# A change to a kernel

A Trainium2 kernel in Tile. Each change is traced through the code before it is run; then its result is given, and at the end why.

## The inputs

From the reference program:

~~~python
D_MODEL = 1024
BATCH = 1
SEQ = 256
DEPTH = 2
CONV_WIDTH = D_MODEL
CONV_TAPS = 3
RWKV_HEAD_DIM = 64
RWKV_WIDTH = D_MODEL
RWKV_HEADS = RWKV_WIDTH // RWKV_HEAD_DIM
RWKV_DECAY_LORA = max(32, int(round(1.8 * D_MODEL ** 0.5 / 32)) * 32)
RWKV_AAA_LORA = max(32, int(round(1.8 * D_MODEL ** 0.5 / 32)) * 32)
RWKV_MV_LORA = max(32, int(round(1.3 * D_MODEL ** 0.5 / 32)) * 32)
RWKV_GATE_LORA = max(32, int(round(0.6 * D_MODEL ** 0.8 / 32)) * 32)
RWKV_GN_EPS = 1e-5 * RWKV_HEAD_DIM
RWKV_COLS = 3 * RWKV_WIDTH + RWKV_DECAY_LORA + RWKV_AAA_LORA + RWKV_GATE_LORA
DILATED_GROUPS = ((128, 1), (512, 4), (2048, 16))
N_DIL_GROUPS = len(DILATED_GROUPS)
ATTN_HEADS_PER_GROUP = 8
ATTN_HEAD_DIM = 64
ATTN_WIDTH = N_DIL_GROUPS * ATTN_HEADS_PER_GROUP * ATTN_HEAD_DIM
ATTN_OUT_WIDTH = ATTN_HEADS_PER_GROUP * ATTN_HEAD_DIM
ATTN_BLOCK = 128
ROT_DIM = ATTN_HEAD_DIM // 4
ROPE_THETA = 500000.0
N_EXPERTS = 16
N_EXPERT_GROUPS = 4
TOP_K = 2
LN_EPS = 1e-5
~~~

The reference program's inputs, by name, type and shape:

~~~text
x: float32 [1, 256, 1024]
positions: int32 [1, 256]
ln_in_g: float32 [1024]
ln_in_b: float32 [1024]
w_in: float32 [2, 1024, 14112]
conv_w: float32 [2, 3, 1024]
rwkv_mu: float32 [2, 3360]
rwkv_w0: float32 [2, 1024]
rwkv_w2: float32 [2, 64, 1024]
rwkv_a0: float32 [2, 1024]
rwkv_a2: float32 [2, 64, 1024]
rwkv_g2: float32 [2, 160, 1024]
rwkv_v0: float32 [1, 1024]
rwkv_v1: float32 [1, 1024, 32]
rwkv_v2: float32 [1, 32, 1024]
rwkv_k_k: float32 [2, 1024]
rwkv_k_a: float32 [2, 1024]
rwkv_r_k: float32 [2, 16, 64]
rwkv_lnx_g: float32 [2, 1024]
rwkv_lnx_b: float32 [2, 1024]
p_a: float32 [2, 1024, 1024]
p_b: float32 [2, 1024, 1024]
p_c: float32 [2, 512, 1024]
w_o: float32 [2, 1024, 1024]
ln1_g: float32 [2, 1024]
ln1_b: float32 [2, 1024]
w_router: float32 [1024, 16]
router_bias: float32 [16]
w_gate: float32 [2, 16, 1024, 512]
w_up: float32 [2, 16, 1024, 512]
w_down: float32 [2, 16, 512, 1024]
ln2_g: float32 [2, 1024]
ln2_b: float32 [2, 1024]
~~~

## The kernel

This version passes the check below. Parts that the changes do not touch are left out, as marked.

~~~python
import math
import numpy as np
import concourse.bass as bass
import concourse.tile as tile
from concourse import mybir
F32 = mybir.dt.float32
F32R = mybir.dt.float32r
I32 = mybir.dt.int32
AF = mybir.ActivationFunctionType
ALU = mybir.AluOpType
AX = mybir.AxisListType
PSUM = bass.MemoryType.PSUM
D = 1024
S = 256
DEPTH = 2
KC = D // 128
NE = 16
CAP = 64
ALPHA = (2 * DEPTH) ** 0.25
LN_EPS = 1e-5
GN_EPS = 1e-5 * 64
C_DECAY = math.exp(-0.5)
GROUPS = ((128, 1), (512, 4), (2048, 16))
NEG = -1e30
FAR = 10000.0
O_GATE, O_CONV, O_RWKV, O_ATTN = 0, 3072, 6144, 9504
def _cm(v):
    return np.ascontiguousarray(v.reshape(-1, 128).T)
# ... lines 29 to 69 left out
_PCOLS = [("mu_r", 8), ("mu_k", 8), ("mu_v", 8), ("mu_l", 3), ("k_a", 8), ("w0", 8), ("a0", 8), ("v0", 8), ("k_k", 8),
          ("r_k", 8), ("lnx_g", 8), ("lnx_b", 8), ("conv", 24), ("lx_g", 8), ("lx_b", 8), ("l1_g", 8), ("l1_b", 8)]
_POFF = {}
# ... lines 73 to 76 left out
NPC = _n
NDV = _POFF["k_k"]
NPAR = 2 * NPC + KC * NE + NE
STAGES = [[(name, j) for stages in o for name, js in [stages.split()] for j in map(int, js)] for o in (
# ... lines 81 to 84 left out
    def wave(j):
        return [("w_in", O_RWKV + i * 1024 + 256 * j, 0) for i in range(3)]
    def attn(hh):
        return [("w_in", O_ATTN + i * 1536 + g * 512 + hh * 256, int(i == 2)) for g in range(3) for i in range(3)]
    def under(name, j):
        i = 0 if name == "p_a" else 2
        return [("w_in", O_GATE + i * 1024 + 256 * j, 0), (name, 256 * j, 1 if name == "p_c" else 0)]
# ... lines 92 to 103 left out
def _layout(inp):
# ... lines 105 to 128 left out
    arr["cst"], arr["cstm"] = _constants()[1]
    def tiles(w, c, rows):
        k = w.shape[0] // 128
        t = w[:, c:c + 256].reshape(k, 128, 256).transpose(1, 0, 2)
        if rows:
            return [t[:, o:o + 4].reshape(128, 1024) for o in range(0, k, 4)]
        return [t[:, :, o:o + 128].reshape(128, 1024) for o in (0, 128)]
# ... lines 136 to 141 left out
        src = {n: f[n][l] for n in ("p_a", "p_b", "p_c", "w_o")}
# ... lines 143 to 176 left out
N4, N2, NG, NP, NZ, NSM, NSS, AHEAD, AHEAD_E, SPLIT, NM, NT = 31, 19, 6, 2, 1, 12, 2, 5, 41, 2, 15, 16
AH = 4
LAG = ((0, 3, 1, 0, 1, 5, 0, 0, 0, 0, 1, 0), (1, 3, 0, 0, 0, 5, 1, 0, 2, 3, 1, 2))
class Net:
    def __init__(self, tc, ap, out, dbg=None):
        self.tc, self.nc, self.ap, self.out, self.dbg = tc, tc.nc, ap, out, dbg
        self.n = 0
    def _t(self, tag, bufs, shape, dt, name, pool=None):
        self.n += 1
        return (pool or self.sb).tile(list(shape), dt, tag=tag, bufs=bufs, name=f"{name}_{self.n}")
    def pair(self, shape, name, dt=F32):
        return [self.t4(shape, name, dt) for _ in range(2)]
    def t4(self, shape, name, dt=F32):
        return self._t("t4", N4, shape, dt, name)
    def t2(self, shape, name, dt=F32):
        return self._t("t2", N2, shape, dt, name, self.wk)
    def tg(self, shape, name, dt=F32):
        return self._t("tg", NG, shape, dt, name)
    def tp(self, shape, name):
        return self._t("tp", NP, shape, F32, name, self.wk)
    def tz(self, shape, name):
        return self._t("tz", NZ, shape, F32, name, self.wk)
    def sm(self, shape, name, dt=F32):
        return self._t("sm", NSM, shape, dt, name)
    def bank(self, name):
        self.n += 1
        return self.ps.tile([128, 512], F32, tag="b", bufs=8, name=f"{name}_{self.n}")
    def show(self, name, ap):
        if self.dbg is not None and name in self.dbg:
            for i in range(2):
                self.nc.sync.dma_start(self.dbg[name][:, i, :], ap[i])
    def c(self, name):
        i, o, w = self.coff[name]
        if i:
            return self.cstm[:, o:o + w]
        return self.cst[:, o - 128:o - 128 + w] if o else self.ident
    def pcol(self, t, l, name, j=0, w=1):
        o = l * (NDV if t is self.dv else NPC) + _POFF[name] + j
        return t[:, o:o + w]
    def rsqrt(self, v, name, tag="sm"):
        nc = self.nc
        n = v.shape[1]
        y = self._t(tag, 4 if tag == "nr" else NSM, [128, n], F32, name + "y")
        t = self.sm([128, n], name + "t")
        nc.vector.tensor_scalar(y.bitcast(I32), v.bitcast(I32), -0.5, 1597463007.0, op0=ALU.mult, op1=ALU.add)
# ... lines 222 to 229 left out
    def norm_params(self, i):
        g = self.t4([128, D], "ng")
        b = self.t4([128, D], "nb")
        n = self.ap["norms"]
        self.nc.sync.dma_start(g, n[2 * i:2 * i + 1, :].to_broadcast([128, D]))
        self.nc.sync.dma_start(b, n[2 * i + 1:2 * i + 2, :].to_broadcast([128, D]))
        return g, b
    def norm_scale(self, st, early=None):
# ... lines 238 to 242 left out
        nc.vector.tensor_scalar(v, mv[:, :, 1], LN_EPS, None, op0=ALU.add)
        if early is not None:
            early(mv)
        r = self.rsqrt(v, "ln", "nr")
        nm = self._t("nr", 4, [128, 2], F32, "nm")
        nc.vector.scalar_tensor_tensor(nm, mv[:, :, 0], -1.0, r, op0=ALU.mult, op1=ALU.mult)
        return r, nm, mv
    def to_cm(self, src):
        for pr in range(KC // 2):
            ps = self.bank("tr")
            for cc in range(2):
                for i in range(2):
                    self.nc.tensor.transpose(ps[:, cc * 256 + i * 128:cc * 256 + i * 128 + 128],
                                             src[i][:, (2 * pr + cc) * 128:(2 * pr + cc) * 128 + 128], self.c("ident"))
            yield pr, ps.rearrange("p (c t) -> p c t", c=2)
    def hilo(self, hi, lo, src, eng=None):
        r = self.nc.scalar.copy(hi, src)
        (eng or self.nc.vector).tensor_tensor(lo, src, hi.bitcast(F32), op=ALU.subtract)
        return r
    def warm(self, t, n=1):
        w = min(t.shape[1], 256)
        for _ in range(n):
            self.tc.keep_in_program_order(self.nc.tensor.matmul(self.wb[:, 0:256].rearrange("p (a b) -> p a b", b=w), self.c("ident"),
                                                                t[:, 0:w].unsqueeze(1).to_broadcast([128, 256 // w, w]), start=True, stop=True))
    def load(self, i):
        s, _, parts = self.plan[i]
        if self.mo is not None and not parts and len(self.inmo) < NM and (self.ahead < AHEAD_E or len(self.inmo) * NT <= self.int4 * NM):
            t = self._t("mo", NM, [128, s.shape[1]], F32, "mo", self.mo)
            self.inmo.add(i)
        else:
            t = self.t4([128, s.shape[1]], "raw")
            self.int4 += 1
        self.nc.sync.dma_start(t, s)
        self.loaded[i] = t
    def load_ahead(self, i, n):
        for j in range(i, min(n + self.ahead, len(self.plan))):
            if j not in self.loaded and (j < n + AHEAD or not self.plan[j][2]):
                self.load(j)
    def raw(self, i):
        self.load_ahead(i, i + 1)
        if self.mo is not None and self.ahead == AHEAD:
            j = next(j for j in range(i, len(self.plan)) if not self.plan[j][2])
            while j in self.loaded:
                j += 1
            if len(self.inmo) < NM:
                self.load(j)
        t = self.loaded[i].rearrange("p (k n) -> p k n", k=self.plan[i][1])
        self.loaded[i] = None
        if i in self.inmo:
            self.inmo.remove(i)
        else:
            self.int4 -= 1
        return t
    def next_raw(self):
        self.asked += 1
        return self.raw(self.asked - 1)
    def open_pool(self, name):
        p = self.tc.tile_pool(name=name, bufs=1)
        return p, p.__enter__()
    def split_ahead(self, eng=None, n=SPLIT + 1):
        r = []
        i = self.asked
        while i < len(self.plan) and not self.plan[i][2]:
            i += 1
        while len(self.pre) < n and i + len(self.pre) < len(self.plan) and self.plan[i + len(self.pre)][2]:
            w = self.raw(i + len(self.pre))
            hi = self.t4(w.shape, "wh", F32R)
            lo = self.t4(w.shape, "wl", F32R)
            r.append(self.hilo(hi, lo, w, eng))
            self.pre.append((hi, lo))
        return r
    def next_parts(self):
        self.split_ahead()
        self.asked += 1
        return self.pre.pop(0)
    def mm3(self, out, lh, ll, rh, rl, first, last):
        nc = self.nc
        nc.tensor.matmul(out, lh, rh, start=first, stop=False)
        nc.tensor.matmul(out, lh, rl, start=False, stop=False)
        nc.tensor.matmul(out, ll, rh, start=False, stop=last)
    def dense_w(self, x, tiles=((0, 128), (0, 128))):
        xh, xl = x
        ps = self.bank("dw")
        for c in range(2):
            if len(tiles[c]) == 0:
                continue
            o, m = tiles[c]
            if o == 0:
                wh, wl = self.next_parts()
            k = wh.shape[1]
            for kk in range(k):
                self.mm3(ps[:m, c * 256:c * 256 + 256], wh[:, kk, o:o + m], wl[:, kk, o:o + m],
                         xh[kk // 4][:, kk % 4, :], xl[kk // 4][:, kk % 4, :], kk == 0, kk == k - 1)
                if kk % 4 == 3:
                    self.pump()
        return ps
    def dense_t(self, x):
        xh, xl = x
        ps = [self.bank("dt") for _ in range(2)]
        for hf in range(2):
            wh, wl = self.next_parts()
            for i in range(2):
                t = slice(128 * i, 128 * i + 128)
                for kk in range(4):
                    self.mm3(ps[i][:, 0:256], xh[hf][:, kk, t], xl[hf][:, kk, t], wh[:, kk, :], wl[:, kk, :],
                             hf + kk == 0, hf + kk == 4)
                self.pump()
        return ps
    def pump(self):
        for g in list(self.chains):
            try:
                next(g)
            except StopIteration:
                self.chains.remove(g)
    def drain_attention(self):
        while any(g.__name__ == "attention" for g in self.chains):
            self.pump()
    def drain(self):
        while self.chains:
            self.pump()
    def shift(self, ps, l, mu, j, dst, m=128, nch=2):
        nc = self.nc
        for c in range(nch):
            z = ps[:m, c * 256:c * 256 + 256]
            d = dst[:m, c, :]
            nc.scalar.activation(d, z, AF.Identity, scale=self.pcol(self.dv, l, mu, j + c)[:m])
            nc.vector.scalar_tensor_tensor(d[:, 1:], z[:, 0:255], self.pcol(self.par, l, mu, j + c)[:m], d[:, 1:],
                                           op0=ALU.mult, op1=ALU.add)
    def sig(self, t):
        self.nc.vector.tensor_scalar(t, t, 0.5, 0.5, op0=ALU.mult, op1=ALU.add)
    def wave(self, l, w, r, k, v, lo, low, vf, yb):
# ... lines 374 to 377 left out
        xh, xl, xg, xs, xv = low
# ... lines 379 to 390 left out
        for _ in range(LAG[l][0]):
# ... lines 392 to 414 left out
        P = self.tp([128, 8, 65], "P")
        nc.gpsimd.memset(P[:, :, 0:1], 1.0)
        nc.scalar.activation(P[:, :, 1:65], cum, AF.Exp, scale=-C_DECAY)
        nc.scalar.activation(cum, cum, AF.Exp, scale=C_DECAY)
# ... lines 419 to 443 left out
        kk = self.t2([128, 2, 256], "kk")
# ... lines 445 to 462 left out
        def ch(t):
            return t.rearrange("p j (c2 par t) -> p (j c2) par t", par=2, t=64)
# ... lines 465 to 475 left out
        PC = self.sm([128, 2, 4, 2], "PC")
# ... lines 477 to 495 left out
        UV = [self.t2([128, 2, 2, 2, 64], f"UV{p}") for p in range(2)]
# ... lines 497 to 502 left out
        for _ in range(LAG[l][1]):
            yield
        Z = self.tz([128, 2, 2, 4, 128], "Z")
# ... lines 506 to 522 left out
        XE = self.t2([128, 2, 8, 32], "XE")
        X, E = XE[:, 0], XE[:, 1]
        Zx = Z.rearrange("p q j (c2 par) t -> p (q j c2) (par t)", par=2)
        def strict(u, a, b):
            o = (1 - u) * 128 + u * 64
            return Zx[64 * u + a:64 * u + a + 32, :, o + b:o + b + 32]
        TF = self.t2([128, 8, 64], "TF")
        nv = n2.rearrange("p q j c -> p (q j c)")
        def scaled(d, u, a, b):
            h = slice(64 * u + a, 64 * u + a + 32)
            nc.vector.tensor_tensor(d[h], strict(u, a, b), nv[h].unsqueeze(2).to_broadcast([32, 8, 32]), op=ALU.mult)
# ... lines 534 to 544 left out
        for _ in range(LAG[l][2]):
            yield
        TT = self.t2([128, 2, 8, 32], "TT")
        T, Tt = TT[:, 0], TT[:, 1]
        WW = self.t2([128, 2, 8, 32], "W")
        lev = self.c("lev")
        def bc(a):
            return a.unsqueeze(1).to_broadcast([128, 8, 32])
        def flat(a):
            return a.rearrange("p i t -> p (i t)")
        def below(lv):
            nc.vector.tensor_tensor(E, X, bc(lev[:, 32 * lv:32 * lv + 32]), op=ALU.mult)
        def prod(lhs, rhs, name):
            b = self.bank(name)
            for i in range(8):
                for h in range(4):
                    hs = slice(32 * h, 32 * h + 32)
                    nc.tensor.matmul(b[hs, i * 32:i * 32 + 32], lhs[hs, i, :], rhs[hs, i, :], start=True, stop=True, tile_position=(32 * h, 32 * h))
            return b[:, 0:256].rearrange("p (i t) -> p i t", t=32)
# ... lines 564 to 571 left out
        for lv in range(1, 5):
            W = WW[:, lv % 2]
# ... lines 574 to 593 left out
        W = WW[:, 1]
# ... lines 595 to 611 left out
        for _ in range(LAG[l][3]):
# ... lines 613 to 616 left out
        for c in range(4):
# ... lines 618 to 628 left out
            G = self.t2([128, 2, 64], "G")
# ... lines 630 to 665 left out
        for _ in range(LAG[l][4]):
            yield
        y8 = y.rearrange("p a b c t -> p (a b c) t")
        sm = self.sm([128, 8], "gs")
        nc.vector.tensor_reduce(sm, y8, axis=AX.X, op=ALU.add)
        nc.vector.tensor_scalar(sm, sm, -1.0 / 64, None, op0=ALU.mult)
        nc.vector.tensor_tensor(y8, y8, sm.unsqueeze(2).to_broadcast([128, 8, 64]), op=ALU.add)
# ... lines 673 to 679 left out
        nc.vector.tensor_tensor(y8, y8, rs.unsqueeze(2).to_broadcast([128, 8, 64]), op=ALU.mult)
        for _ in range(LAG[l][5]):
# ... lines 682 to 694 left out
    def router_tables(self):
        nc = self.nc
        self.gw, self.gsum = [], []
        for l in range(DEPTH):
            gw = self.const.tile([128, KC, NE], F32, name=f"gw{l}")
# ... lines 700 to 708 left out
            gsum = self.const.tile([128, 2, NE], F32, name=f"gsum{l}")
# ... lines 710 to 712 left out
    def rope_tables(self):
# ... lines 714 to 728 left out
        self.sin = self.const.tile([128, S], F32, name="sin")
        self.cos = self.const.tile([128, S], F32, name="cos")
        nc.scalar.activation(self.sin, a, AF.Sin)
        nc.scalar.activation(m, a, AF.Sin, scale=0.5)
        nc.vector.tensor_tensor(m, m, m, op=ALU.mult)
        nc.vector.tensor_scalar(self.cos, m, -2.0, 1.0, op0=ALU.mult, op1=ALU.add)
    def attention(self, l, hh, g, q, k, v, st, yc):
        nc = self.nc
        for _ in range(LAG[l][6]):
            yield
        T = []
# ... lines 740 to 750 left out
        for _ in range(LAG[l][7]):
# ... lines 752 to 755 left out
        mx = self.sm([128, 2, 2, 2], "mx")
# ... lines 757 to 774 left out
        for _ in range(LAG[l][8]):
            yield
        nm = self.sm([128, 8], "nmx")
# ... lines 778 to 793 left out
        for _ in range(LAG[l][9]):
# ... lines 795 to 808 left out
        for _ in range(LAG[l][10]):
# ... lines 810 to 828 left out
        def bc(a):
            return a.unsqueeze(2).to_broadcast([128, 8, 64])
        if g == 0:
            acc = self.t2([128, 8, 64], "acc")
            nc.vector.tensor_copy(acc, ov)
            st.append((acc, den, nm))
        else:
            dn = self.sm([128, 8], "dn")
            nc.vector.tensor_tensor(dn, den0, al, op=ALU.mult)
            nc.vector.tensor_tensor(den, dn, den, op=ALU.add)
            nc.vector.tensor_tensor(acc, acc, bc(al), op=ALU.mult)
            nc.vector.tensor_tensor(acc, acc, ov, op=ALU.add)
            st.append((acc, den, nm))
        yield
        if g == 2:
# ... lines 844 to 857 left out
            bv = b.rearrange("p (c t) -> p c t", c=2)
            self.hilo(hi[0][:, 2 * hh:2 * hh + 2, :], lo[0][:, 2 * hh:2 * hh + 2, :], bv)
            yield
    def mixer(self, l, h, vf):
        nc = self.nc
        self.ahead = AHEAD
        wk, self.wk = self.open_pool(f"wk{l}")
        self.cstm = self._t("tm", 1, self.ap["cstm"].shape, F32, "cstm", self.wk)
        src, (r, nm, mv) = h
        self.wb = self.bank("warm")
        self.warm(self.ident, 0)
        self.warm(mv.rearrange("p i n -> p (i n)"), 0 if l else 4)
        self.warm(nm, 0 if l else 4)
        h = self.pair([128, D], "h")
        for hf in range(2):
            o = slice(512 * hf, 512 * hf + 512)
            nc.scalar.activation(h[0][:, o], src[0][hf], AF.Identity, bias=nm[:, 0:1], scale=r[:, 0:1])
            nc.vector.tensor_scalar(h[1][:, o], src[1][hf], r[:, 1:2], nm[:, 1:2], op0=ALU.mult, op1=ALU.add)
        first = self.split_ahead(nc.gpsimd) if l == 0 else None
        x = (self.pair([128, 4, S], "xh", F32R), self.pair([128, 4, S], "xl", F32R))
        import contextlib
        with self.tc.issue_after(first[0].ins) if l == 0 else contextlib.nullcontext():
            for pr, ps in self.to_cm(h):
                o = slice(2 * pr % 4, 2 * pr % 4 + 2)
                t = self.t2([128, 2, 256], "xc")
                for c in range(2):
                    g, b = self.pcol(self.par, l, "lx_g", 2 * pr + c), self.pcol(self.par, l, "lx_b", 2 * pr + c)
                    if c:
                        nc.vector.tensor_scalar(t[:, c, :], ps[:, c, :], g, b, op0=ALU.mult, op1=ALU.add)
                    else:
                        nc.scalar.activation(t[:, c, :], ps[:, c, :], AF.Identity, bias=b, scale=g)
                self.hilo(x[0][pr // 2][:, o, :], x[1][pr // 2][:, o, :], t)
        self.warm(nm, 0 if l else 4)
        lA = self.t2([128, 2, 256], "lA")
        ps = self.dense_w(x, ((0, 128), (0, 128)))
        pt = self.dense_w(x, ((0, 64 if l else 32), ()))
        xh = self.t2([128, 2, 256], "xrh", F32R)
        xg = self.t2([128, 2, 256], "xg", F32R)
        xs = self.t2([128, 2, 256], "xs", F32R)
        xl, xs = xs[:, 0, :], xs[:, 1, :]
        xv = self._t("tv", 1, [128, 256], F32R, "xv", self.wk) if l else None
        def lows():
            for i in range(2):
                self.shift(ps[:, i * 256:i * 256 + 256], l, "mu_l", i, lA[:, i:i + 1, :], 128, 1)
            xt = self.t2([128, 2, 256], "xt")
            nc.gpsimd.memset(xt, 0.0)
            self.shift(pt, l, "mu_l", 2, xt[:, 0:1, :], 32, 1)
            yield
            xr = self.t2([128, 2, 256], "xr")
            nc.scalar.activation(xr[0:64, 0, :], lA[0:64, 0, :], AF.Tanh)
            nc.scalar.activation(lA[:, 1, :], lA[:, 1, :], AF.Tanh, scale=0.5)
            nc.scalar.activation(xt[0:32, 0, :], xt[0:32, 0, :], AF.Tanh, scale=0.5)
            nc.vector.tensor_copy(xr[0:64, 1, :], lA[64:128, 0, :])
            nc.vector.tensor_copy(xr[64:128, 1, :], lA[64:128, 0, :])
# ... lines 912 to 918 left out
            nc.scalar.copy(xh, xr)
            nc.scalar.copy(xg[:, 0, :], lA[:, 1, :])
            for i in (32, 64):
                nc.vector.tensor_copy(xt[i:i + 32], xt[0:32])
            yield
            for i in range(2):
                o = slice(64 * i, 64 * i + 64)
                nc.vector.tensor_tensor(xl[o], xr[o, i], xh[o, i].bitcast(F32), op=ALU.subtract)
            nc.vector.tensor_tensor(xg[:, 1, :], lA[:, 1, :], xg[:, 0, :].bitcast(F32), op=ALU.subtract)
            for i, t in enumerate((xs, xv)[:l + 1]):
                nc.scalar.copy(t, xt[:, i, :])
            yield
            for i, t in enumerate((xs, xv)[:l + 1]):
                nc.vector.tensor_tensor(t[64:96], xt[64:96, i, :], t[64:96].bitcast(F32), op=ALU.subtract)
        self.chains.append(lows())
        low = xh, xl, xg, xs, xv
        self.tc.keep_in_program_order(nc.sync.dma_start(self.cstm, self.ap["cstm"]))
        yb = self.pair([128, 4, S], "yb")
        def wave(w):
            lo = self.t4([128, 4, 256], "lo")
# ... lines 939 to 969 left out
        def two(ps):
            return ps.rearrange("p (c t) -> p c t", c=2)
        def gate():
            ps = self.dense_w(x)
            t = self.tg([128, 2, 256], "gate")
            nc.scalar.activation(t, two(ps), AF.Tanh, scale=0.5)
            return t
        def under(t, ps, m):
            nc.vector.scalar_tensor_tensor(t, t, 1.0, two(ps), op0=ALU.add, op1=ALU.mult)
            if m is not None:
                nc.vector.tensor_tensor(t, m, t, op=ALU.add)
            return t
# ... lines 982 to 1003 left out
        for n, (what, j) in enumerate(STAGES[l]):
# ... lines 1005 to 1015 left out
            elif what == "attn":
                if not yc:
                    yc = ([self.t4([128, 4, 256], "ych", F32R)], [self.t4([128, 4, 256], "ycl", F32R)])
                attn(j, yc)
            else:
                if what == "p_c":
                    self.drain_attention()
                t = gate()
                m[j] = under(t, self.dense_w(ya) if what == "p_a" else self.dense_w(yc, ((0, 128), (128, 128))), m[j])
        gb = [gate() for _ in range(4)]
        self.drain()
        ybs = (self.pair([128, 4, S], "ybh", F32R), self.pair([128, 4, S], "ybl", F32R))
        for i in range(2):
            self.hilo(ybs[0][i], ybs[1][i], yb[i])
        wk.__exit__(None, None, None)
        mo, self.mo = self.open_pool(f"mo{l}")
        self.mo_pool = mo
        mm = (self.pair([128, 4, S], "mh", F32R), self.pair([128, 4, S], "ml", F32R))
        h = self.pair([128, D], "h")
        for i in range(2):
            nc.sync.dma_start(h[i], self.hsave[l, i])
        g, b = self.norm_params(2 * l)
        for j in range(4):
            o = slice(2 * j % 4, 2 * j % 4 + 2)
            mh, ml = mm[0][j // 2][:, o, :], mm[1][j // 2][:, o, :]
            t = under(gb[j], self.dense_w(ybs), m[j])
            nc.scalar.activation(mh, t, AF.Copy, scale=0.5)
            nc.vector.scalar_tensor_tensor(ml, t, 0.5, mh.bitcast(F32), op0=ALU.mult, op1=ALU.subtract)
            if j < 2:
# ... lines 1045 to 1049 left out
        def block(j, ps):
# ... lines 1051 to 1056 left out
            for cc in range(2):
                for i in range(2):
                    nc.tensor.transpose(b[:, cc * 256 + i * 128:cc * 256 + i * 128 + 128],
                                        h[i][:, (2 * j + cc) * 128:(2 * j + cc) * 128 + 128], self.c("ident"))
            hc = self.tg([128, 2, 256], "hc")
            nc.scalar.copy(hc.rearrange("p a b -> p (a b)"), b)
            self.last_hc = hc.rearrange("p a b -> p (a b)")
# ... lines 1064 to 1070 left out
        self.drain()
        self.wb = self.bank("warm")
        self.warm(self.last_hc, 4)
        lg = self.sm([128, 2, NE], "lg")
        def centred(mv):
            for i in range(2):
                nc.vector.scalar_tensor_tensor(lg[:, i, :], gsum[:, 0, :], mv[:, i, 0:1], lb[i][:, 0:NE], op0=ALU.mult, op1=ALU.subtract)
        r, nm, _ = self.norm_scale(st, centred)
        for i in range(2):
            nc.vector.scalar_tensor_tensor(lg[:, i, :], lg[:, i, :], r[:, i:i + 1], gsum[:, 1, :], op0=ALU.mult, op1=ALU.subtract)
        return h, r, nm, lg
    def moe(self, l, u, r, nm, lg):
        nc = self.nc
        self.ahead = AHEAD_E
        nc.scalar.activation(u[0], u[0], AF.Identity, bias=nm[:, 0:1], scale=r[:, 0:1])
        nc.gpsimd.tensor_scalar(u[1], u[1], r[:, 1:2], nm[:, 1:2], op0=ALU.mult, op1=ALU.add)
        self.load_ahead(self.asked, self.asked)
        def s16(n):
            return self.sm([128, 2, NE], n)
        def s2(n):
            return self.sm([128, 2], n)
        def b16(a):
            return a.unsqueeze(2).to_broadcast([128, 2, NE])
        V = nc.vector
        self.warm(lg.rearrange("p i e -> p (i e)"), 1)
        mx = s2("mx")
        V.tensor_reduce(mx, lg, axis=AX.X, op=ALU.min)
        sm = s2("sm")
        ex = s16("ex")
        for i in range(2):
            nc.scalar.activation(ex[:, i, :], lg[:, i, :], AF.Exp, bias=mx[:, i:i + 1], scale=-1.0, accum_out=sm[:, i:i + 1])
        sel = s16("sel")
        for i in range(2):
            V.scalar_tensor_tensor(sel[:, i, :], self.rbias, sm[:, i:i + 1], ex[:, i, :], op0=ALU.mult, op1=ALU.add)
        def before(a, n, name):
            d = self._t("sq", 2, [128, n, 4, 4], F32, name)
            V.tensor_tensor(d, a.unsqueeze(2).to_broadcast([128, n, 4, 4]), a.unsqueeze(3).to_broadcast([128, n, 4, 4]), op=ALU.subtract)
            d16 = d.rearrange("p n a b -> p n (a b)")
            V.tensor_tensor(d16, d16, self.c("before").unsqueeze(1).to_broadcast([128, n, 16]), op=ALU.is_gt)
            c = self.sm([128, n, 4], name)
            V.tensor_reduce(c, d, axis=AX.X, op=ALU.add)
            return c
        self.warm(sel.rearrange("p i e -> p (i e)"), 1)
        sv = sel.rearrange("p i (g e) -> p (i g) e", e=4)
        ce = before(sv, 8, "ce")
        self.warm(ce.rearrange("p i e -> p (i e)"), 1)
        t = self.sm([128, 8, 4], "two")
        V.scalar_tensor_tensor(t, ce, 1.5, sv, op0=ALU.is_lt, op1=ALU.mult)
        self.warm(t.rearrange("p i e -> p (i e)"), 1)
        gs = self.sm([128, 2, 4], "gs")
        V.tensor_reduce(gs.rearrange("p i g -> p (i g)"), t, axis=AX.X, op=ALU.add)
        cg = before(gs, 2, "cg").rearrange("p i g -> p (i g)").unsqueeze(2).to_broadcast([128, 8, 4])
        mask = s16("mask")
        mv = mask.rearrange("p i (g e) -> p (i g) e", e=4)
        V.scalar_tensor_tensor(mv, cg, 4.0, ce, op0=ALU.mult, op1=ALU.add)
        V.tensor_scalar(mv, mv, 1.5, None, op0=ALU.is_lt)
        rb = self.bank("rk")
        m32 = mask.rearrange("p i e -> p (i e)")
        nc.tensor.matmul(rb[:, 0:2 * NE], self.c("tri"), m32, start=True, stop=False)
        nc.tensor.matmul(rb[:, NE:2 * NE], self.c("ones"), mask[:, 0, :], start=False, stop=True)
        rr = s16("rr")
        V.scalar_tensor_tensor(rr, mask, -FAR, rb[:, 0:2 * NE].rearrange("p (i e) -> p i e", i=2), op0=ALU.mult, op1=ALU.add)
        io = self.c("place").unsqueeze(1).to_broadcast([128, 4, 64])
        def places(g):
            o = self.tg([128, 2, 4, 64], "O", F32R)
            e = slice(4 * g, 4 * g + 4)
            for i in range(2):
                V.tensor_tensor(o[:, i], io, rr[:, i, e].unsqueeze(2).to_broadcast([128, 4, 64]), op=ALU.is_equal)
            return o
        self.warm(rr.rearrange("p i e -> p (i e)"), 0)
        nxt = places(0)
        comb = s16("comb")
        V.tensor_tensor(comb, ex, mask, op=ALU.mult)
        V.tensor_reduce(sm, comb, axis=AX.X, op=ALU.add)
        V.reciprocal(sm, sm)
        V.tensor_scalar(sm, sm, 0.5, None, op0=ALU.mult)
        V.tensor_tensor(comb, comb, b16(sm), op=ALU.mult)
        cb = self.bank("cn")
        nc.tensor.matmul(cb[:, 0:2 * NE], self.c("ones"), m32, start=True, stop=True)
        ct = self.sm([128, NE], "ct")
        V.tensor_copy(ct, cb[:, 0:NE])
        V.tensor_tensor(ct, ct, cb[:, NE:2 * NE], op=ALU.add)
        cnt = self.sm([128, 1], "cnt")
        V.tensor_reduce(cnt, ct, axis=AX.X, op=ALU.max)
        cnti = self.sm([128, 1], "cnti", I32)
        V.tensor_copy(cnti, cnt)
        pick = self.pick
        for i in range(2):
            wh, wl = (pick[:, (1 - i) * (128 + 2 * NE) + NE * j:(1 - i) * (128 + 2 * NE) + NE * j + NE] for j in range(2))
            self.hilo(wh, wl, comb[:, i, :])
        over = s16("over")
        V.scalar_tensor_tensor(over, rr, CAP - FAR, comb, op0=ALU.is_ge, op1=ALU.mult)
        acc = [[self.bank("acc") for _ in range(2)] for _ in range(2)]
        def gather(O, xg, k):
            b = self.bank("g")
            for kk in range(2):
                parts = [(t[i], i) for t in (us or (u,)) for i in range(2)]
                for n, (t, i) in enumerate(parts):
                    o = O[:, i].rearrange("p e t -> p (e t)")
                    nc.tensor.matmul(b[:, kk * 256:kk * 256 + 256], t[:, (k + kk) * 128:(k + kk) * 128 + 128],
                                     o if us else o.bitcast(F32), start=(n == 0), stop=(n == len(parts) - 1))
            for kk in range(2):
                d = xg[k // 4][:, (k + kk) % 4, :, :].rearrange("p a t -> p (a t)")
                sc, bi = self.pcol(self.par, l, "l1_g", k + kk), self.pcol(self.par, l, "l1_b", k + kk)
                if kk:
                    V.tensor_scalar(d, b[:, 256:512], sc, bi, op0=ALU.mult, op1=ALU.add)
                else:
                    nc.scalar.activation(d, b[:, 0:256], AF.Identity, bias=bi, scale=sc)
        def rows(O, p, pp, ot, cs):
            n = 2 * NE
            b = self.bank("ot")
            for i in range(2):
                o = O[:, i, 2 * pp:2 * pp + 2, :].rearrange("p e t -> p (e t)")
                nc.tensor.matmul(b[:, 128 * i:128 * i + 128 + n], o, pick[:, n * (1 - i):n * (1 - i) + 128 + n], start=(i == 0), stop=(i == 1), skip_group_check=True)
            V.tensor_copy(ot[:, pp, :].rearrange("p (a t) -> p a t", a=2), b[:, 0:256 + 2 * n].rearrange("p (a t) -> p a t", a=2)[:, :, 0:128])
            for e in range(2):
                h = slice(64 * e, 64 * e + 64)
                w = b[h, 128:128 + n].rearrange("p (a e) -> p e a", a=2)[:, 2 * p + 2 * pp + e, :]
                V.tensor_reduce(cs[h, pp:pp + 1], w, axis=AX.X, op=ALU.add)
        def back(p, hf, ot, yy):
            for i in range(2):
                for y in yy:
                    nc.tensor.matmul(acc[i][hf], ot[:, p % 2, i * 128:i * 128 + 128], y, start=(p == 0 and y is yy[0]),
                                     stop=(p == NE // 2 - 1 and y is yy[1]))
        st = self.sm([128, 2, 2, 6], "st")
        def stats(hf):
            for i in range(2):
                V.bn_stats(st[:, i, hf, :], acc[i][hf])
        us = None
        xg = self.pair([128, 4, 2, 128], "xg")
        for k in range(0, AH, 2):
            gather(nxt, xg, k)
        late = None
        def alpha(hf):
            for part in us:
                for i in range(2):
                    nc.tensor.matmul(acc[i][hf], pick[:, 2 * NE:2 * NE + 128], part[i][:, hf * 512:hf * 512 + 512], start=False, stop=False)
        for p in range(NE // 2):
            if p == NE // 2 - 1:
                most = nc.values_load(cnti[0:1, 0:1], min_val=0, max_val=S)
                for i in range(2):
                    nc.scalar.activation(us[0][i], u[i], AF.Copy, scale=ALPHA)
                    V.scalar_tensor_tensor(us[1][i], u[i], ALPHA, us[0][i].bitcast(F32), op0=ALU.mult, op1=ALU.subtract)
            gu = [self.bank("gu") for _ in range(2)]
            for what in range(2):
                b = gu[what]
                for k in range(KC):
                    if k % 2 == 0:
                        raw = [self.next_raw() for _ in range(2)]
                        if p == 0 and what == 0 and k + AH < KC:
                            gather(nxt, xg, k + AH)
                        elif p == 0 and what == 0 and us is None:
                            us = (self.pair([128, D], "uh", F32R), self.pair([128, D], "ul", F32R))
                            for i in range(2):
                                self.hilo(us[0][i], us[1][i], u[i])
                    if what and k == 4 and p % 2 == 0:
                        rows(nxt, p, 1, ot, cs)
                        if p + 2 < NE // 2:
                            nxt, xn = places(p // 2 + 1), self.pair([128, 4, 2, 128], "xg")
                    for e in range(2):
                        nc.tensor.matmul(b[64 * e:64 * e + 64, :], xg[k // 4][:, k % 4, p % 2, 64 * e:64 * e + 64], raw[e][:, k % 2, :],
                                         start=(k == 0), stop=(k == KC - 1))
                if what == 0:
                    if late is not None:
                        back(*late)
                    if p % 2 == 0:
                        ot, cs = self.tg([128, 2, 256], "OT", F32R), self.sm([128, 2], "cs")
                        rows(nxt, p, 0, ot, cs)
            if p == NE // 2 - 2:
                for i in range(2):
                    for n, op in zip(gb, (ALU.mult, ALU.add)):
                        nc.gpsimd.tensor_tensor(u[i], u[i], n, op=op)
            t = self.tg([128, 512], "th")
            nc.scalar.activation(t, gu[0], AF.Tanh, scale=0.5)
            V.scalar_tensor_tensor(t, t, 1.0, gu[0], op0=ALU.add, op1=ALU.mult)
            V.tensor_tensor(t, t, gu[1], op=ALU.mult)
            more = p + 2 - p % 2 < NE // 2
            if more:
                gather(nxt, xn, p % 2 * 4)
            elif p == NE // 2 - 1:
                alpha(0)
            b = self.bank("ht")
            for k in range(4):
                nc.tensor.transpose(b[:, k * 128:k * 128 + 128], t[:, k * 128:k * 128 + 128], self.c("ident"))
            ht = self.tg([128, 4, 128], "hT")
            nc.scalar.copy(ht.rearrange("p a b -> p (a b)"), b)
            if more:
                gather(nxt, xn, p % 2 * 4 + 2)
            if p == NE // 2 - 1:
                alpha(1)
            if p == NE // 2 - 3:
                gb = self.norm_params(1 + 2 * l)
            yy = []
            for hf in range(2):
                b = self.bank("db")
                for k in range(4):
                    if k % 2 == 0:
                        raw = [self.next_raw() for _ in range(2)]
                    if p == NE // 2 - 1 and hf and k == 2:
                        back(p, 0, ot, yy[0])
                        stats(0)
                        self.mo = None
                        self.split_ahead(n=2)
                    for e in range(2):
                        nc.tensor.matmul(b[64 * e:64 * e + 64, :], ht[:, k, 64 * e:64 * e + 64], raw[e][:, k % 2, :],
                                         start=(k == 0), stop=(k == 3))
                yh, yl = self.tg([128, 512], "yh", F32R), self.tg([128, 512], "yl", F32R)
                w = cs[:, p % 2:p % 2 + 1]
                last = nc.scalar.activation(yh, b, AF.Copy, scale=w)
                V.scalar_tensor_tensor(yl, b, w, yh.bitcast(F32), op0=ALU.mult, op1=ALU.subtract)
                yy.append((yh, yl))
            if p < NE // 2 - 1:
                back(p, 0, ot, yy[0])
            late = p, 1, ot, yy[1]
            if p % 2:
                xg = xn
        back(*late)
        stats(1)
        with self.tc.If(most > CAP):
            self.rest(l, acc, over, u, [t.rearrange("p k a t -> p k (a t)") for t in xg], [w.rearrange("p k n -> p (k n)") for w in raw],
                      (t, ht))
            stats(0)
            stats(1)
        self.mo_pool.__exit__(None, None, None)
        return acc, self.norm_scale(st)
    def rest(self, l, acc, over, u, uc, bufs, half):
        nc = self.nc
        for k in range(KC):
            b = self.bank("ru")
            for i in range(2):
                nc.tensor.transpose(b[:, 128 * i:128 * i + 128], u[i][:, 128 * k:128 * k + 128], self.c("ident"))
            nc.scalar.copy(uc[k // 4][:, k % 4, :], b[:, 0:S])
        nc.sync.dma_start(self.ovd.rearrange("e p i -> p i e"), over)
        with self.tc.For_i(0, NE, 1) as e:
            oe = self.sm([128, 2], "oe")
            nc.sync.dma_start(oe, self.ovd[bass.ds(e, 1)].rearrange("a p i -> p (a i)"))
            def part(w, k):
                t = bufs[self.turn]
                self.turn = 1 - self.turn
                nc.sync.dma_start(t, self.ap["we"][l, bass.ds(e, 1), w].rearrange("a p n -> p (a n)"))
                return t.rearrange("p (k n) -> p k n", k=k)
            for i in range(2):
                gu = []
                for what in range(2):
                    b = self.bank("rg")
                    for k in range(KC):
                        if k % 2 == 0:
                            w = part(4 * what + k // 2, 2)
                        nc.tensor.matmul(b, uc[k // 4][:, k % 4, 128 * i:128 * i + 128], w[:, k % 2, :], start=(k == 0), stop=(k == KC - 1))
                    gu.append(b)
                t, ht = half
                nc.scalar.activation(t, gu[0], AF.Tanh, scale=0.5)
                nc.vector.scalar_tensor_tensor(t, t, 1.0, gu[0], op0=ALU.add, op1=ALU.mult)
                nc.vector.tensor_tensor(t, t, gu[1], op=ALU.mult)
                b = self.bank("rh")
                for k in range(4):
                    nc.tensor.transpose(b[:, k * 128:k * 128 + 128], t[:, k * 128:k * 128 + 128], self.c("ident"))
                nc.scalar.copy(ht.rearrange("p a b -> p (a b)"), b)
                for hf in range(2):
                    b = self.bank("rd")
                    for k in range(4):
                        if k % 2 == 0:
                            w = part(8 + 2 * hf + k // 2, 2)
                        nc.tensor.matmul(b, ht[:, k, :], w[:, k % 2, :], start=(k == 0), stop=(k == 3))
                    nc.vector.tensor_scalar(t, b, oe[:, i:i + 1], None, op0=ALU.mult)
                    nc.vector.tensor_tensor(acc[i][hf], t, acc[i][hf], op=ALU.add)
    def build(self, serial=False, layers=DEPTH):
        nc, tc, ap = self.nc, self.tc, self.ap
        self.serial = serial
        self.chains, self.pre, self.turn = [], [], 0
        with tc.tile_pool(name="const", bufs=1) as self.const, tc.tile_pool(name="sb", bufs=1) as self.sb, \
                tc.tile_pool(name="ps", bufs=1, space=PSUM) as self.ps:
            h = self.pair([128, D], "h")
            for i in range(2):
                nc.sync.dma_start(h[i], ap["x"][128 * i:128 * i + 128, :])
            self.coff, cst = _constants()
            self.ident = self.const.tile([128, 128], F32, name="ident")
            nc.sync.dma_start(self.ident, ap["cst"][:, 0:128])
            self.par = self.const.tile([128, NPAR], F32, name="par")
            nc.sync.dma_start(self.par, ap["par"])
            self.cst = self.const.tile([128, cst[0].shape[1] - 128], F32, name="cst")
            nc.sync.dma_start(self.cst, ap["cst"][:, 128:])
            self.plan, self.loaded, self.asked, self.ahead = [], {}, 0, AHEAD
            self.mo, self.inmo, self.int4 = None, set(), 0
            for l in range(DEPTH):
                o = 0
# ... lines 1357 to 1368 left out
            self.pick = self.const.tile([128, 128 + 4 * NE], F32R, name="pick")
            nc.scalar.copy(self.pick[:, 2 * NE:2 * NE + 128], self.ident)
            self.dv = self.const.tile([128, DEPTH * NDV], F32, name="dv")
# ... lines 1372 to 1384 left out
            self.hsave = nc.dram_tensor("hsave", (DEPTH, 2, 128, D), F32).ap()
            self.ovd = nc.dram_tensor("ovd", (NE, 128, 2), F32).ap()
            vf = nc.dram_tensor("vfirst", (128, KC, S), F32).ap()
# ... lines 1388 to 1400 left out
_IN = ["x", "pos", "cst", "cstm", "par", "wm", "wl", "lo", "lov", "we", "norms"]
def kernel(**inputs):
    import concourse.bacc as bacc
    from concourse.bass_utils import run_bass_kernel_spmd
    arr = _layout(inputs)
    nc = bacc.Bacc("TRN2", target_bir_lowering=False, num_devices=1)
    aps = {n: nc.dram_tensor(f"in_{n}", arr[n].shape, mybir.dt.from_np(arr[n].dtype), kind="ExternalInput").ap() for n in _IN}
    out = nc.dram_tensor("out_h", (S, D), F32, kind="ExternalOutput").ap()
    with tile.TileContext(nc) as tc:
        Net(tc, aps, out).build()
    r = run_bass_kernel_spmd(nc, [{f"in_{n}": arr[n] for n in _IN}], core_ids=[0])
    return r.results[0]["out_h"].reshape(1, S, D)
~~~

## The check

Each version is built for the chip and then run in the instruction-level simulator with its race detector on. The run must end, and the outputs must be finite and agree with the reference within bounds. A version can fail by a data race, a semaphore race, a deadlock, NaN or inf, wrong values, a read of memory that it has not written, or a refusal by the build. The simulator fills memory that was never written with NaN and refuses most reads of bytes that still belong to an earlier tile. Tile gives a tile its slot at its first write; tiles of one tag take their slots in the order in which the code first writes them, while other ready work may be reordered; a deadlock over slots is found when the kernel is built.

## Change 1, to the kernel above

~~~diff
--- before.py
+++ after.py
@@ -266,7 +266,7 @@
                                                                 t[:, 0:w].unsqueeze(1).to_broadcast([128, 256 // w, w]), start=True, stop=True))
     def load(self, i):
         s, _, parts = self.plan[i]
-        if self.mo is not None and not parts and len(self.inmo) < NM and (self.ahead < AHEAD_E or len(self.inmo) * NT <= self.int4 * NM):
+        if self.mo is not None and not parts and len(self.inmo) < NM and (self.ahead == AHEAD or len(self.inmo) * NT <= self.int4 * NM):
             t = self._t("mo", NM, [128, s.shape[1]], F32, "mo", self.mo)
             self.inmo.add(i)
         else:
@@ -867,13 +867,16 @@
         self.wb = self.bank("warm")
         self.warm(self.ident, 0)
         self.warm(mv.rearrange("p i n -> p (i n)"), 0 if l else 4)
-        self.warm(nm, 0 if l else 4)
         h = self.pair([128, D], "h")
         for hf in range(2):
             o = slice(512 * hf, 512 * hf + 512)
             nc.scalar.activation(h[0][:, o], src[0][hf], AF.Identity, bias=nm[:, 0:1], scale=r[:, 0:1])
-            nc.vector.tensor_scalar(h[1][:, o], src[1][hf], r[:, 1:2], nm[:, 1:2], op0=ALU.mult, op1=ALU.add)
-        first = self.split_ahead(nc.gpsimd) if l == 0 else None
+            last = nc.vector.tensor_scalar(h[1][:, o], src[1][hf], r[:, 1:2], nm[:, 1:2], op0=ALU.mult, op1=ALU.add)
+        if l == 0:
+            first = self.split_ahead(nc.gpsimd, 1)
+        else:
+            with self.tc.issue_after(last.ins):
+                self.split_ahead(n=1)
         x = (self.pair([128, 4, S], "xh", F32R), self.pair([128, 4, S], "xl", F32R))
         import contextlib
         with self.tc.issue_after(first[0].ins) if l == 0 else contextlib.nullcontext():
@@ -1081,7 +1084,7 @@
         return h, r, nm, lg
     def moe(self, l, u, r, nm, lg):
         nc = self.nc
-        self.ahead = AHEAD_E
+        self.ahead = AHEAD_E - 7
         nc.scalar.activation(u[0], u[0], AF.Identity, bias=nm[:, 0:1], scale=r[:, 0:1])
         nc.gpsimd.tensor_scalar(u[1], u[1], r[:, 1:2], nm[:, 1:2], op0=ALU.mult, op1=ALU.add)
         self.load_ahead(self.asked, self.asked)
@@ -1098,7 +1101,7 @@
         sm = s2("sm")
         ex = s16("ex")
         for i in range(2):
-            nc.scalar.activation(ex[:, i, :], lg[:, i, :], AF.Exp, bias=mx[:, i:i + 1], scale=-1.0, accum_out=sm[:, i:i + 1])
+            last_ex = nc.scalar.activation(ex[:, i, :], lg[:, i, :], AF.Exp, bias=mx[:, i:i + 1], scale=-1.0, accum_out=sm[:, i:i + 1])
         sel = s16("sel")
         for i in range(2):
             V.scalar_tensor_tensor(sel[:, i, :], self.rbias, sm[:, i:i + 1], ex[:, i, :], op0=ALU.mult, op1=ALU.add)
@@ -1130,15 +1133,19 @@
         nc.tensor.matmul(rb[:, NE:2 * NE], self.c("ones"), mask[:, 0, :], start=False, stop=True)
         rr = s16("rr")
         V.scalar_tensor_tensor(rr, mask, -FAR, rb[:, 0:2 * NE].rearrange("p (i e) -> p i e", i=2), op0=ALU.mult, op1=ALU.add)
+        last_o = [None]
         io = self.c("place").unsqueeze(1).to_broadcast([128, 4, 64])
         def places(g):
             o = self.tg([128, 2, 4, 64], "O", F32R)
             e = slice(4 * g, 4 * g + 4)
             for i in range(2):
-                V.tensor_tensor(o[:, i], io, rr[:, i, e].unsqueeze(2).to_broadcast([128, 4, 64]), op=ALU.is_equal)
+                last_o[0] = V.tensor_tensor(o[:, i], io, rr[:, i, e].unsqueeze(2).to_broadcast([128, 4, 64]), op=ALU.is_equal)
             return o
-        self.warm(rr.rearrange("p i e -> p (i e)"), 0)
         nxt = places(0)
+        us = (self.pair([128, D], "uh", F32R), self.pair([128, D], "ul", F32R))
+        with self.tc.issue_after(last_ex.ins), self.tc.issue_after(last_o[0].ins):
+            for i in range(2):
+                self.hilo(us[0][i], us[1][i], u[i])
         comb = s16("comb")
         V.tensor_tensor(comb, ex, mask, op=ALU.mult)
         V.tensor_reduce(sm, comb, axis=AX.X, op=ALU.add)
@@ -1161,14 +1168,13 @@
         over = s16("over")
         V.scalar_tensor_tensor(over, rr, CAP - FAR, comb, op0=ALU.is_ge, op1=ALU.mult)
         acc = [[self.bank("acc") for _ in range(2)] for _ in range(2)]
-        def gather(O, xg, k):
-            b = self.bank("g")
-            for kk in range(2):
-                parts = [(t[i], i) for t in (us or (u,)) for i in range(2)]
-                for n, (t, i) in enumerate(parts):
-                    o = O[:, i].rearrange("p e t -> p (e t)")
-                    nc.tensor.matmul(b[:, kk * 256:kk * 256 + 256], t[:, (k + kk) * 128:(k + kk) * 128 + 128],
-                                     o if us else o.bitcast(F32), start=(n == 0), stop=(n == len(parts) - 1))
+        def gather(O, b, k, kks=range(2), parts=range(2)):
+            for kk in kks:
+                for part in parts:
+                    for i in range(2):
+                        nc.tensor.matmul(b[:, kk * 256:kk * 256 + 256], us[part][i][:, (k + kk) * 128:(k + kk) * 128 + 128],
+                                         O[:, i].rearrange("p e t -> p (e t)"), start=(kk + part + i == 0), stop=(part + i == 2), skip_group_check=True)
+        def gathered(xg, b, k):
             for kk in range(2):
                 d = xg[k // 4][:, (k + kk) % 4, :, :].rearrange("p a t -> p (a t)")
                 sc, bi = self.pcol(self.par, l, "l1_g", k + kk), self.pcol(self.par, l, "l1_b", k + kk)
@@ -1196,10 +1202,13 @@
         def stats(hf):
             for i in range(2):
                 V.bn_stats(st[:, i, hf, :], acc[i][hf])
-        us = None
         xg = self.pair([128, 4, 2, 128], "xg")
-        for k in range(0, AH, 2):
-            gather(nxt, xg, k)
+        first = [(self.bank("g"), k) for k in range(0, AH, 2)]
+        for b, k in first:
+            gather(nxt, b, k, parts=(0,))
+        for b, k in first:
+            gather(nxt, b, k, parts=(1,))
+            gathered(xg, b, k)
         late = None
         def alpha(hf):
             for part in us:
@@ -1208,6 +1217,7 @@
         for p in range(NE // 2):
             if p == NE // 2 - 1:
                 most = nc.values_load(cnti[0:1, 0:1], min_val=0, max_val=S)
+            if p == NE // 2 - 2:
                 for i in range(2):
                     nc.scalar.activation(us[0][i], u[i], AF.Copy, scale=ALPHA)
                     V.scalar_tensor_tensor(us[1][i], u[i], ALPHA, us[0][i].bitcast(F32), op0=ALU.mult, op1=ALU.subtract)
@@ -1218,25 +1228,24 @@
                     if k % 2 == 0:
                         raw = [self.next_raw() for _ in range(2)]
                         if p == 0 and what == 0 and k + AH < KC:
-                            gather(nxt, xg, k + AH)
-                        elif p == 0 and what == 0 and us is None:
-                            us = (self.pair([128, D], "uh", F32R), self.pair([128, D], "ul", F32R))
-                            for i in range(2):
-                                self.hilo(us[0][i], us[1][i], u[i])
-                    if what and k == 4 and p % 2 == 0:
-                        rows(nxt, p, 1, ot, cs)
-                        if p + 2 < NE // 2:
+                            bg = self.bank("g")
+                            gather(nxt, bg, k + AH)
+                            gathered(xg, bg, k + AH)
+                    if k == 4 and p % 2 == 0:
+                        if what == 0:
+                            ot, cs = self.tg([128, 2, 256], "OT", F32R), self.sm([128, 2], "cs")
+                        rows(nxt, p, what, ot, cs)
+                        if what and p + 2 < NE // 2:
                             nxt, xn = places(p // 2 + 1), self.pair([128, 4, 2, 128], "xg")
                     for e in range(2):
                         nc.tensor.matmul(b[64 * e:64 * e + 64, :], xg[k // 4][:, k % 4, p % 2, 64 * e:64 * e + 64], raw[e][:, k % 2, :],
                                          start=(k == 0), stop=(k == KC - 1))
                 if what == 0:
-                    if late is not None:
+                    if p == 0:
+                        self.ahead = AHEAD_E
+                    elif p < NE // 2 - 2:
                         back(*late)
-                    if p % 2 == 0:
-                        ot, cs = self.tg([128, 2, 256], "OT", F32R), self.sm([128, 2], "cs")
-                        rows(nxt, p, 0, ot, cs)
-            if p == NE // 2 - 2:
+            if p == NE // 2 - 4:
                 for i in range(2):
                     for n, op in zip(gb, (ALU.mult, ALU.add)):
                         nc.gpsimd.tensor_tensor(u[i], u[i], n, op=op)
@@ -1246,19 +1255,24 @@
             V.tensor_tensor(t, t, gu[1], op=ALU.mult)
             more = p + 2 - p % 2 < NE // 2
             if more:
-                gather(nxt, xn, p % 2 * 4)
-            elif p == NE // 2 - 1:
-                alpha(0)
+                kg = p % 2 * 4
+                bg = [self.bank("g") for _ in range(2)]
+                gather(nxt, bg[0], kg)
+                gathered(xn, bg[0], kg)
+                gather(nxt, bg[1], kg + 2, (0,))
+            else:
+                alpha(p % 2)
             b = self.bank("ht")
             for k in range(4):
                 nc.tensor.transpose(b[:, k * 128:k * 128 + 128], t[:, k * 128:k * 128 + 128], self.c("ident"))
             ht = self.tg([128, 4, 128], "hT")
             nc.scalar.copy(ht.rearrange("p a b -> p (a b)"), b)
             if more:
-                gather(nxt, xn, p % 2 * 4 + 2)
-            if p == NE // 2 - 1:
-                alpha(1)
-            if p == NE // 2 - 3:
+                gather(nxt, bg[1], kg + 2, (1,))
+                gathered(xn, bg[1], kg + 2)
+            else:
+                back(*late)
+            if p == NE // 2 - 5:
                 gb = self.norm_params(1 + 2 * l)
             yy = []
             for hf in range(2):
@@ -1269,8 +1283,6 @@
                     if p == NE // 2 - 1 and hf and k == 2:
                         back(p, 0, ot, yy[0])
                         stats(0)
-                        self.mo = None
-                        self.split_ahead(n=2)
                     for e in range(2):
                         nc.tensor.matmul(b[64 * e:64 * e + 64, :], ht[:, k, 64 * e:64 * e + 64], raw[e][:, k % 2, :],
                                          start=(k == 0), stop=(k == 3))
@@ -1285,6 +1297,7 @@
             if p % 2:
                 xg = xn
         back(*late)
+        self.mo = None
         stats(1)
         with self.tc.If(most > CAP):
             self.rest(l, acc, over, u, [t.rearrange("p k a t -> p k (a t)") for t in xg], [w.rearrange("p k n -> p (k n)") for w in raw],
~~~

### Trace

1. Hunks in order.
 - `load`: the test becomes `self.ahead == AHEAD`.
 - `mixer`: one `warm` goes; `last` names a DVE op; `split_ahead` runs with n=1, for layer 1 inside `issue_after(last.ins)`.
 - `moe` head: `ahead` is 34; `last_ex` names an ACT op.
 - `places`: `last_o` is recorded. The four `us` tiles (tag t4) are made and filled here.
 - `gather` / `gathered`: matmuls and evacuation are split; `start` is set once per bank.
 - Prologue: two `g` banks, hi parts first, then lo parts.
 - ALPHA rescale of `us` moves from p=7 to p=6.
 - `rows(…,0)`, `OT` and `cs` move to k=4 of what=0. `back(*late)` moves for p=6,7. `ahead` becomes 41 after the first what=0 loop.
 - `u` update by `gb` moves from p=6 to p=4; `norm_params` from p=5 to p=3; `alpha` goes to p=6 and 7.
 - `self.mo = None` moves after the last `back`; the `split_ahead(n=2)` there is removed.

2. `load` and ahead. In the mixer `ahead` is 5, so the new test is true as the old one was. In `moe` 34 and 41 both take the ratio test. Without the change, 34 would have passed `< AHEAD_E`.

3. Mixer. For l=0 `pre` starts empty (`self.pre` is `[]` in `build`), so n=1 yields one entry and `first[0]` exists, unless unseen build lines add entries. For l=1 `first` is read only under `if l == 0`. `pre` is empty there: the last w_o `next_parts` stops at a non-part plan entry, and the only `split_ahead` in `moe` is gone. `self.mo` is None by then, so raws go to t4. The edge points from a later DVE subtract to an earlier DVE op, which is no cycle.

4. Does `gather` lose a half-bank? For one bank the calls are kk=0 part 0 i=0 (start), kk=0 i=1, kk=1 i=0 with start False, and so on. The Trainium skill's PSUM page says the start clears the bits over the whole 2 KiB bank of the written quadrants, and a matmul without it overwrites where the bit is clear. So columns 256:512 are overwritten first by hi i=0, then added to. Part 1 adds to both. Could kk=1 come before the start? Both write the same bank of one tile, kk=0 comes earlier in the code, and Tile gives two TensorE instructions there queue order. No other group shares that bank tile. This holds for the split prologue and for `bg[1]`, whose part 1 follows the transposes: those write another bank.

5. Who writes `us` before its first reader? `hilo` after `nxt = places(0)` writes all four from `u`, which ACT and GpSimd normalise at the top of `moe`. The hi/lo F32R pair was already the operand of the later gathers, with O exact 0/1, so values hold. The two `issue_after` edges bind the ACT copies after `last_ex` and the DVE subtracts after `last_o`; both targets are earlier.

6. `us` lifetime. Gathers run while `p + 2 - p % 2 < 8`: p=5 gives 6, p=6 gives 8. The last gather is in p=5; the rescale opens p=6. `gb` is bound late in p=3 and used at p=4; `u` has no reader but that update between the first `hilo` and the p=6 rescale. `rest` sees `u` with the gain and bias, as before.

7. Accumulators. `back(*late)`: p=1..5 at the end of what=0 does late 0..4; p=6 and p=7 do late 5 and 6 in the `else`; late 7 follows the loop. Each happens once. The acc groups start at p=0, before `alpha(0)` at p=6 and `alpha(1)` at p=7. `back(7, 0)` and `stats(0)` come after alpha(0); the final `back` and `stats(1)` after alpha(1). The sum is complete.

8. Tag tg, 6 slots. At p=2, k=4: O, old OT, late yh and yl, new OT make 5. After `back`, O new, OT, th, hT, yh0, yl0 make 6; th and then hT free for yh1, yl1. At p=6: old OT, yh, yl, new OT, th, hT make 6, since `rows(nxt, 6, 1)` was O's last reader and no new O is made; `back` then frees three. At p=7 `back(p, 0, …)` frees yh0, yl0 before yh1, while th and hT stay for `rest`. No block.

9. Banks, 8 slots, 4 kept by acc from its first write. In a steady p: gu0, ot, gu1, ot, bg0, bg1, ht, db, db. ot empties by DVE; `t` needs gu0 and gu1 read before ht's transposes; ht then takes a freed bank. Four suffice, even with both bg held.

10. Tag t4, 31 slots, in first-write order. Taking 14 prefetched tiles in `mo`: 34 loads put one more there and 19 in t4; with u 2, us 4, xg 2 that is 27, so `us` and `xg` fit at once. Raw 0 loads tile 34 to t4; raws 1 to 7 load 35–41 to mo. Raw 8 with ahead 41 loads 42 to mo and 43–49 to t4, making 27. Raw 15 loads 56 to t4, so before `xn[0]` the demand is 36, plus 1: tiles 14 to 19 must be consumed. 14 and 15 fall in p=0's up products, 16–19 in its down products, and those need ht, not xn. The waiting `gathered` writes only hold two banks, and other ready work may go ahead.

11. Is a later xn circular? For `xn[1]` at p=1 xg is released, so demand is 27+2+4+1+1=35 and four raws must go: 43–46, in p=1's down part. At p=3: 88–91, same part. `gb` then needs two more, 99 and 100, in p=4's first loop, which needs only xg. Its update depends on `gb` and `u` alone, so it frees both. At p=4 `xn[0]` needs five of 112–118. At p=5 134–139 are mo tiles, so 140–143 must go, all in p=5's down part, while `xn[1]` is needed only at p=6 from k=4. Two banks held by bg leave two for db and gu0. Tight, but no cycle.

12. `cs` precedes its readers at `w = cs[…]`; `st` stays first written at `stats(0)`. `values_load` stays at p=7. `mo` closes after every expert tile is taken, and no raw call lies between the last one and `self.mo = None`. New operands are the old ones moved: no GpSimd access to PSUM, output of 256 columns.

13. Weighing: the riskiest new access is the half-bank start in `gather`, closed by `start=(kk + part + i == 0)` with the bank-wide clear. Next is t4 order with `us` and `gb` earlier, closed by the counts in steps 10 and 11, which rest partly on left-out lines for the prefetched tiles. No printed line yields a fault, so the forecast is a pass, with a slot deadlock as the residual risk.

Verdict before the run: it passes the check (chance of passing: 84 in 100).

### Result

The version passed the check. It also gave the right result on a Trainium2 chip.

## Why change 1 passed

A near version read memory that it had not written, or went out of bounds:

~~~text
RuntimeError: Attempt to read data for sbuf tensor xg_1158_8228 (id: 856) accessed memory that's potentially conflicting with
  - raw_1080_7995 (line 186, 
~~~

From that version to this one:

~~~diff
--- before.py
+++ after.py
@@ -1256,9 +1256,9 @@
             more = p + 2 - p % 2 < NE // 2
             if more:
-                k = p % 2 * 4
+                kg = p % 2 * 4
                 bg = [self.bank("g") for _ in range(2)]
-                gather(nxt, bg[0], k)
-                gathered(xn, bg[0], k)
-                gather(nxt, bg[1], k + 2, (0,))
+                gather(nxt, bg[0], kg)
+                gathered(xn, bg[0], kg)
+                gather(nxt, bg[1], kg + 2, (0,))
             else:
                 alpha(p % 2)
@@ -1269,6 +1269,6 @@
             nc.scalar.copy(ht.rearrange("p a b -> p (a b)"), b)
             if more:
-                gather(nxt, bg[1], k + 2, (1,))
-                gathered(xn, bg[1], k + 2)
+                gather(nxt, bg[1], kg + 2, (1,))
+                gathered(xn, bg[1], kg + 2)
             else:
                 back(*late)
~~~

The place that could most easily have broken is the second half of each `xn` gather, because it resumes after another loop. `gather(nxt, bg[1], kg + 2, (0,))` runs before `for k in range(4)` of the transposes, which leaves `k` at 3; the call with `(1,)` and `gathered(xn, bg[1], kg + 2)` run after it. The fourth argument of `gather` is `kks`, so the two calls split the bank by half, kk=0 and then kk=1, each with hi and lo. `kg = p % 2 * 4` keeps its value, so chunks 2 and 3 are filled at even `p`, and 6 and 7 at odd `p`.

The near version held this index in `k`. After the loop `k + 2` was 5 at every `p`: the kk=1 products, hi and lo, used column block 6, and `gathered` wrote `xn[1]` chunks 1 and 2. Chunks 2 and 3 of `xn[0]`, and 3 of `xn[1]`, were never written. After `xg = xn` the gate matmuls read `xg[k // 4][:, k % 4, ...]` at k=2, where the slot still held a `raw` tile. The message names `xg_1158_8228` against `raw_1080_7995`; the exact chunk is likely, not printed. The rule comes from the code: a Python loop rebinds its variable in the enclosing function. That a read of another tile's bytes is refused is the message's.

The trace in hindsight. The result matched, but the place the near version broke was never tested. Step 4 came closest: it said that part 1 of `bg[1]` "follows the transposes", though what follows is kk=1 with both parts, since `(1,)` is passed as `kks`; and it checked only the bank, not that their loop rebinds `k` while `kg` survives. Its bank-wide start argument is sound and carries the other main risk. Step 4 also has a false order: "kk=0 i=1, kk=1 i=0" holds only for the prologue's `parts=(0,)` calls; every other `gather` that starts a bank next does kk=0 part 1. Step 7 puts all acc starts at p=0; `acc[i][1]` starts with late 0, which runs at p=1. The tile counts of step 10 recompute with 14 prefetched tiles, and so do those of step 11 for p=1 and p=5. At p=3 and p=4 only 26 raw tiles, not 27, are ahead in t4 after the last up raw, so three (88–90) and four (112, 114–116) must go, and `gb` waits on 91 and 98; the conclusion stands. They rest on left-out lines for the 14 prefetched tiles, as does step 3 on `build`. The pass settles the slot deadlock doubt for this build.

To carry over. When a change splits one helper call into two with other code between them, check that every index used by the second half is not rebound by a loop in between, and that the chunks written cover all chunks later read.
